# A change to a kernel

A Trainium2 kernel in Tile. Each change is traced through the code before it is run; then its result is given, and at the end why.

## The inputs

From the reference program:

~~~python
D_MODEL = 1024
BATCH = 1
SEQ = 256
DEPTH = 2
GRID_W = 64
CTX_LEN = 256
N_Q_HEADS = 8
N_KV_HEADS = 2
GQA_GROUP = N_Q_HEADS // N_KV_HEADS
HEAD_DIM = 64
ATTN_W = N_Q_HEADS * HEAD_DIM
KV_W = N_KV_HEADS * HEAD_DIM
ROPE_THETA = 10000.0
Q_BLOCK = 128
ATTN_SCALE = HEAD_DIM ** -0.5
CHUNK = 128
SG_GROUPS = 4
SG_GROUP_W = 128
SG_W = SG_GROUPS * SG_GROUP_W
FT_GROUPS = 4
FT_GROUP_W = 128
FT_W = FT_GROUPS * FT_GROUP_W
N_BRANCH = 3
BRANCH_W = 512
OFF_Q = 0
OFF_K = OFF_Q + ATTN_W
OFF_V = OFF_K + KV_W
OFF_U = OFF_V + KV_W
OFF_SGV = OFF_U + SG_W
OFF_FT = OFF_SGV + SG_W
OFF_GATE = OFF_FT + FT_W
IN_W = OFF_GATE + N_BRANCH * D_MODEL
D_FF = 2816
N_EXPERTS = 8
TOP_K = 2
D_FF_EXPERT = 3584
N_DENSE = (DEPTH + 1) // 2
N_MOE = DEPTH // 2
DEEPNORM_ALPHA = (2 * DEPTH) ** 0.25
DEEPNORM_BETA = (8 * DEPTH) ** -0.25
LN_EPS = 1e-6
RMS_EPS = 1e-6
kernel_name = "hybrid_gated_attn_sgmlp_fourier_moe_dit"
_drawn_inputs = setup_inputs
def setup_inputs(seed: int = 0) -> dict:
    key = jax.random.key(seed)
    ks = jax.random.split(key, 24)
    def nrm(k, shape, scale):
        return jax.random.normal(k, shape, jnp.float32) * scale
    d = D_MODEL
    col_scale = jnp.ones((IN_W,), jnp.float32).at[OFF_V:OFF_V + KV_W].set(DEEPNORM_BETA)
    return {
        'x': nrm(ks[0], (BATCH, SEQ, d), 1.0),
        'c': nrm(ks[1], (BATCH, d), 1.0),
        'ctx': nrm(ks[2], (BATCH, CTX_LEN, d), 1.0),
        'c_ctx': nrm(ks[3], (d,), 1.0),
        'w_mod': nrm(ks[4], (DEPTH, d, 6 * d), d ** -0.5),
        'b_mod': nrm(ks[5], (DEPTH, 6 * d), 0.02),
        'w_in': nrm(ks[6], (DEPTH, d, IN_W), d ** -0.5) * col_scale,
        'q_norm': 1.0 + nrm(ks[7], (DEPTH, HEAD_DIM), 0.02),
        'k_norm': 1.0 + nrm(ks[8], (DEPTH, HEAD_DIM), 0.02),
        'sg_w': nrm(ks[9], (DEPTH, SG_GROUPS, CHUNK, CHUNK), CHUNK ** -0.5),
        'sg_b': 1.0 + nrm(ks[10], (DEPTH, SG_GROUPS, CHUNK), 0.02),
        'w_branch': nrm(ks[11], (DEPTH, N_BRANCH, BRANCH_W, d), BRANCH_W ** -0.5),
        'w_out': nrm(ks[12], (DEPTH, d, d), d ** -0.5 * DEEPNORM_BETA),
        'ln1_g': 1.0 + nrm(ks[13], (DEPTH, d), 0.02),
        'ln1_b': nrm(ks[14], (DEPTH, d), 0.02),
        'ln2_g': 1.0 + nrm(ks[15], (DEPTH, d), 0.02),
        'ln2_b': nrm(ks[16], (DEPTH, d), 0.02),
        'ffn_w_gate': nrm(ks[17], (N_DENSE, d, D_FF), d ** -0.5),
        'ffn_w_up': nrm(ks[18], (N_DENSE, d, D_FF), d ** -0.5 * DEEPNORM_BETA),
        'ffn_w_down': nrm(ks[19], (N_DENSE, D_FF, d), D_FF ** -0.5 * DEEPNORM_BETA),
        'router': nrm(ks[20], (N_MOE, d, N_EXPERTS), d ** -0.5),
        'exp_w_gate': nrm(ks[21], (N_MOE, N_EXPERTS, d, D_FF_EXPERT), d ** -0.5),
        'exp_w_up': nrm(ks[22], (N_MOE, N_EXPERTS, d, D_FF_EXPERT), d ** -0.5 * DEEPNORM_BETA),
        'exp_w_down': nrm(ks[23], (N_MOE, N_EXPERTS, D_FF_EXPERT, d), D_FF_EXPERT ** -0.5 * DEEPNORM_BETA),
    }
def setup_inputs(seed=0):
    import zlib
    import numpy as np
    out = dict(_drawn_inputs(seed))
    spreads = {}
    factors = {'ctx': 8.0, 'b_mod': 3.443, 'q_norm': 38.826, 'k_norm': 38.886, 'sg_b': 24.69}
    for name, (base, spread) in spreads.items():
        noise = np.random.default_rng([zlib.crc32(name.encode()), seed]).standard_normal(out[name].shape)
        drawn = base * np.exp(spread * noise) if base else spread * noise
        out[name] = __import__('jax').numpy.asarray(drawn.astype(out[name].dtype))
    for name, factor in factors.items():
        out[name] = (out[name] * factor).astype(out[name].dtype)
    return out
~~~

## The kernel

This version passes the check below. Parts that the changes do not touch are left out, as marked.

~~~python
from collections import deque
from contextlib import ExitStack, contextmanager
from itertools import islice
import concourse.bass as bass
import concourse.tile as tile
from concourse import mybir
from concourse.bass import ds
F32 = mybir.dt.float32
F32R = mybir.dt.float32r
BF = mybir.dt.bfloat16
I32 = mybir.dt.int32
AF = mybir.ActivationFunctionType
OP = mybir.AluOpType
AX = mybir.AxisListType
D = 1024
T = 256
FF = 2816
FE = 3584
NE = 8
EPS = 1e-6
ALPHA = 4.0 ** 0.25
DEPTH = 2
# ... lines 23 to 29 stand in the diff
    'au0123456 bp ad0123456 bu0123456 cp bd0123456 cu0123456 dp cd0123456 du0123456 dd0123456',
)
U_FT, U_SGV, U_U, U_Q, U_KV, U_GATE = 0, 2, 4, 6, 8, 9
MOD_GROUPS = ((0, 2), (1, 3), (4, 5), (6, 8), (7, 9), (10, 11))
class Act:
    def __init__(self, hi=None, lo=None):
        self.h, self.l = hi or [], lo or []
    def parts(self, kt, b):
        i, j = divmod(kt, 4)
        s = slice(b * 128, (b + 1) * 128)
        return self.h[i][:, j, s], self.l[i][:, j, s] if self.l else None
class Joint:
    def __init__(self):
        self.h, self.l = [], []
    def parts(self, kt, b):
        i, j = divmod(kt, 2)
        s = slice(b * 128, (b + 1) * 128)
        return self.h[i][:, j, s], self.l[i][:, j, s]
class Pair:
    def __init__(self, kind):
        self.kind, self.flat, self.aT, self.sums, self.work, self.done = kind, {}, {}, None, {}, 0
        self.shared = self.py = None
        self.small = (False, kind == 'mixed')
class Mixed:
    def __init__(self, first, second):
        self.first, self.second = first, second
    def parts(self, kt, i):
        if i:
            return self.second[:, kt, :], None
        return self.first[:, 0, kt, :], self.first[:, 1, kt, :]
class Side:
    def __init__(self, gen):
        self.gen, self.done, self.result = gen, False, None
    def step(self):
        if not self.done:
            try:
                next(self.gen)
            except StopIteration as e:
                self.done, self.result = True, e.value
def ahead(gen, n):
    q = deque()
    for item in gen:
        q.append(item)
        if len(q) > n:
            yield q.popleft()
    yield from q
def mixer_units(l, s):
    inu = lambda u, n=512: [(('w_inu', l, u + i), n) for i in range(n // 256)]
    one = lambda u: [(('w_inu', l, u), 512)]
    P = one(U_FT) + one(U_SGV) + one(U_FT + 1) + one(U_SGV + 1) + inu(U_U) + inu(U_Q)
    if s == 'L':
        P += inu(U_KV, 256) * 2
    gate = lambda n, hh: inu(U_GATE + (n * 2 + hh) * 2)
    branch = lambda n, hh: [(('w_branchu', l, n, hh), 512)]
    for n in (2, 1):
        for hh in range(2):
            P += gate(n, hh) + branch(n, hh)
    P += gate(0, 0) + gate(0, 1) + branch(0, 0) + branch(0, 1)
    return P + [(('w_outu', l, u), 512) for u in range(4)]
def ffn_units():
    f = lambda a, b, n=512: [(('ffnu', u), n) for u in range(a, b)]
    up = lambda c: f(4 * c, 4 * c + 4) if c < 5 else f(20, 22, 256)
    last = up(5) + f(30, 33, 1024)
    return up(0) + up(0) + up(1) + f(22, 26) + up(2) + up(3) + f(26, 30) + up(4) + last + last
class Net:
    def __init__(self, ctx, tc, I, O):
        self.tc, self.nc, self.I, self.O = tc, tc.nc, I, O
        self.side, self.slow, self.ticks, self.slow_every = deque(), deque(), 0, 3
        self.rate, self.credit = 1.0, 0.0
        pool = lambda name, **k: ctx.enter_context(tc.tile_pool(name=name, **k))
        self.const = pool("const", bufs=1)
        self.t4p = pool("t4", bufs=18)
        self.t2p = pool("t2", bufs=7)
        self.u2p = pool("u2", bufs=4)
        self.smp = pool("sm", bufs=16)
        self.xp = pool("xp", bufs=4)
        self.psum = [tc.tile_pool(name=n, bufs=b, space=bass.MemoryType.PSUM)
                     for n, b in (("ps", 4), ("sd", 2), ("pt", 2))]
        self.ps, self.sd, self.pt = (p.__enter__() for p in self.psum)
        self.dram = pool("dr", bufs=1, space=bass.MemoryType.DRAM)
# ... lines 110 to 113 left out
    def kt4(self, shape, dt=F32):
        return self.mixc.tile(shape, dt, name="kt4", tag="kt4", bufs=2)
    def g4(self, shape, dt=F32):
        return self.g4p.tile(shape, dt, name="g4", tag="g4")
    def u2(self, shape, dt=F32):
        return self.u2p.tile(shape, dt, name="u2", tag="u2")
# ... lines 120 to 122 left out
        return self.ps.tile(list(shape), dt, name="mm", tag="mm")
# ... lines 124 to 126 left out
        return self.pt.tile(list(shape), dt, name="tr", tag="tr")
# ... lines 128 to 170 left out
    def mm3(self, out, a, w, first, last):
        (ah, al), (wh, wl) = a, w
        mm = self.nc.tensor.matmul
        mm(out, ah, wh, start=first, stop=False)
        mm(out, ah, wl, start=False, stop=False)
        mm(out, al, wh, start=False, stop=last)
# ... lines 177 to 186 left out
                    hi = self.hip.tile([128, a2, n], F32R, name="hi", tag="hi")
# ... lines 188 to 191 left out
        w, o, hi, lo = next(self.stream)
# ... lines 193 to 198 left out
    def linear(self, act, units, n, outs, k0=0, first=True, last=True):
        a = 2048 // n
        nk = a * len(units)
        for u, what in enumerate(units):
            for _ in range(2):
                o, hi, lo = self.half(what)
                for b, out in outs:
                    for j in range(hi.shape[1]):
                        kt = u * a + o + j
                        self.mm3(out, act.parts(k0 + kt, b), (hi[:, j, :], lo[:, j, :]),
                                 first and kt == 0, last and kt == nk - 1)
# ... lines 210 to 253 left out
        nc, I, c = self.nc, self.I, self.const
# ... lines 255 to 279 left out
        nc, I, c = self.nc, self.I, self.mixc
# ... lines 281 to 290 left out
        hi = c.tile([128, 2, 128], F32R, name="dch")
# ... lines 292 to 298 left out
    def layer_consts(self, l):
        nc, I, c = self.nc, self.I, self.mixc
# ... lines 301 to 304 left out
        self.sgb = c.tile([128, 4], F32, name="sgb", bufs=2)
        nc.sync.dma_start(self.sgb, I['sg_bT'][l])
        self.gn, self.tab = {}, {}
        for w in ('q', 'k'):
            g = c.tile([128, 64], F32, name=w + "g", bufs=2)
            nc.sync.dma_start(g, I[w + '_norm'][l].partition_broadcast(128))
            t = c.tile([128, 2, 2, 64], F32, name=w + "tab", bufs=2)
# ... lines 312 to 318 left out
    def g_mod(self, l, g, acc=None, load=None):
        nc, I = self.nc, self.I
# ... lines 321 to 344 left out
        mc = self.const.tile([128, 2, 2, 4], F32, name=f"mc{g}", bufs=2)
# ... lines 346 to 380 left out
    def g_modulate(self, act, tiles, l, s, which, t4=None, kind=None):
# ... lines 382 to 406 left out
        ps = [self.mmps((128, n)) for _ in range(2)]
# ... lines 408 to 434 left out
        ps = self.zcols(l, act, U_KV, 256)
# ... lines 436 to 466 left out
        ps = self.zcols(l, act, U_Q)
# ... lines 468 to 538 left out
        py = None
# ... lines 540 to 552 left out
    def g_sgv(self, gs):
# ... lines 554 to 556 left out
        for b in range(2):
            g = gs[b]
# ... lines 559 to 603 left out
    def g_fourier(self, fh, fl):
# ... lines 605 to 608 left out
        for g in range(0, 6, 2):
            if g < 4:
                p = self.sdps((128, 2, 256))
                for i in range(2):
                    gs = slice((g + i) * 128, (g + i + 1) * 128)
                    for b in range(2):
                        self.mm3(p[:, i, :], (fh[:, b, gs], fl[:, b, gs]), self.dl[b], b == 0, b == 1)
# ... lines 616 to 634 left out
        ps = self.zcols(l, act, U_GATE + (n * 2 + hh) * 2)
# ... lines 636 to 639 left out
    def out_kept(self, aT, ps, w, b, u):
        for o, hi, lo in (k[1:] for k in w if k[0] == u):
            for j in range(2):
                self.mm3(ps[b][u % 2], aT.parts(4 * (u // 2) + o + j, b), (hi[:, j, :], lo[:, j, :]),
# ... lines 644 to 658 left out
    def residual_half(self, x, hh, p, gate, alpha, sums=None):
# ... lines 660 to 662 left out
        nc.vector.tensor_mul(t, p, gate[:, s])
# ... lines 664 to 683 left out
    def mixer(self, l, s, act, kv_c=None, early=None):
        nc, I = self.nc, self.I
        self.rate = (1.9, 1.85, 1.95)[2 * l + (s == 'C')]
        zf, zv = ([self.mmps() for _ in range(2)] for _ in range(2))
        lin = lambda u, z, k: self.linear(act, [('w_inu', l, u + k)], 512, list(enumerate(z)), k0=4 * k,
                                          first=k == 0, last=k == 1)
# ... lines 690 to 704 left out
        gs = []
        for b in range(2):
            g = self.u2([128, 4, 128])
            nc.scalar.activation(g, zv[b].rearrange("p (g d) -> p g d", d=128), AF.Gelu_apprx_tanh)
            gs.append(g)
        sv = self.spawn(self.g_sgv(gs))
        ps = self.zcols(l, act, U_U)
# ... lines 712 to 742 left out
        ps = [[self.mmps() for _ in range(2)] for _ in range(2)]
# ... lines 744 to 749 left out
        for u in range(4):
            if u == 2:
                self.need(tr)
            self.linear(aT, [('w_outu', l, u)], 512, [(b, ps[b][u % 2]) for b in range(2)],
                        k0=4 * (u // 2), first=u < 2, last=u >= 2)
        return [self.finish(s, ps, rows)]
    def ffn(self, sL, sC):
        nc, I = self.nc, self.I
        acts, aT = {'L': self.need(sL)}, Joint()
        def up(c, ss):
# ... lines 760 to 766 left out
            gs = []
            for w in range(2):
# ... lines 769 to 785 left out
                for g, p in enumerate(z):
                    if w == 0:
                        a = self.u2([128, 2, 256])
                        nc.scalar.activation(a, p, AF.Silu)
                        gs.append(a)
                    else:
                        nc.vector.tensor_mul(gs[g], gs[g], p)
            t0 = 2 * (c % 2)
            for g, a in enumerate(gs):
# ... lines 795 to 800 left out
        def down(p):
            for hh in range(2):
                ps = [self.mmps() for _ in range(4)]
                for k in range(2):
                    self.linear(aT, [('ffnu', 22 + 4 * p + 2 * hh + k)], 512, list(enumerate(ps)), k0=4 * k,
                                first=k == 0, last=k == 1)
                for i, s in enumerate('LC'):
                    for b in range(2):
                        self.residual_half(self.x[s][b], hh, ps[2 * i + b], rows[s], ALPHA if p == 0 else 1.0)
            aT.h.clear()
            aT.l.clear()
# ... lines 812 to 818 left out
        down(0)
        up(2, 'LC')
        up(3, 'LC')
        down(1)
# ... lines 823 to 825 left out
        def last(s):
# ... lines 827 to 831 left out
            for k in range(3):
                for _ in range(2):
                    o, hi, lo = self.half(('ffnu', 30 + k))
                    kt = 2 * k + o
                    for b in range(2):
                        for hh in range(2):
                            c = slice(hh * 512, (hh + 1) * 512)
                            self.mm3(ps[b][hh], aT.parts(kt, b + 2 * (s == 'C')), (hi[:, 0, c], lo[:, 0, c]),
# ... lines 840 to 842 left out
        return last
    def moe_consts(self):
        nc, I, c = self.nc, self.I, self.moec
# ... lines 846 to 851 left out
        self.iota = {'whole': it[:, 0:3:2], 'mixed': it[:, 0:2], 'tiny': it[:, 3:5]}
# ... lines 853 to 857 left out
        self.before = ld('before', [128, 2, 8, 8])
# ... lines 859 to 862 left out
    def last_out(self, aT, rows, ps, w):
# ... lines 864 to 909 left out
        last = turn(0, xn0)
        with self.tc.issue_after(last.ins):
# ... lines 912 to 934 left out
        mm = nc.tensor.matmul
# ... lines 936 to 961 left out
        valid = self.sm([128, 6, 2])
        V.tensor_reduce(valid.rearrange("p a b -> p (a b)"), a, op=OP.add, axis=AX.X)
        ld = self.sm([128, 6])
        V.tensor_tensor(ld, ef[:, :, 0], ef[:, :, 1], op=OP.not_equal)
        self.ldb = c.tile([128, 6], I32, name="ldb")
        V.tensor_mul(self.ldb, ld, valid[:, :, 1])
        few, k = self.sm([128, 2, 8]), self.sm([128, 2])
        for i, most in ((0, 64.5), (1, 32.5)):
            V.scalar_tensor_tensor(few[:, i, :], p[:, 16:24], most, a[:, 2 * STATIC_PAIRS - 3 + i, :],
                                   op0=OP.is_gt, op1=OP.mult)
        V.tensor_reduce(k[:, 0:1], few.rearrange("p a b -> p (a b)"), op=OP.add, axis=AX.X)
        self.kind = c.tile([128, 1], I32, name="kind")
        V.scalar_tensor_tensor(self.kind, ld[:, 0:1], 2.0, k[:, 0:1], op0=OP.mult, op1=OP.add)
        gid = self.t2([128, 2, 8])
        V.scalar_tensor_tensor(gid, ib[:, None, :].to_broadcast([128, 2, 8]), 128.0,
                               p[:, 0:16].rearrange("p (b e) -> p b e", b=2), op0=OP.mult, op1=OP.add)
        for k in range(2):
            t = self.t2([128, 2, 8])
            V.scalar_tensor_tensor(t, rank, float(k), gid, op0=OP.is_equal, op1=OP.mult)
            V.tensor_reduce(self.gms[:, 0, k, :], t, op=OP.add, axis=AX.X)
        return L, rank, valid
    def choices(self, L, rank, valid, j0):
        nc, c = self.nc, self.moec
        V = nc.vector
        np_ = self.sm([128, 1])
        V.tensor_reduce(np_, valid[:, :, 0], op=OP.add, axis=AX.X)
        V.tensor_scalar_max(self.npairs, np_, float(STATIC_PAIRS))
        ms = self.sm([128, 2, 2])
        for k in range(2):
            t = self.sm([128, 2, 8])
            V.scalar_tensor_tensor(t, rank, float(k), L, op0=OP.is_equal, op1=OP.mult)
            V.tensor_reduce(ms[:, k, :], t, op=OP.add, axis=AX.X)
        d = self.sm([128, 2])
        V.tensor_sub(d, ms[:, 1, :], ms[:, 0, :])
        ex = self.sm([128, 2])
        nc.scalar.activation(ex, d, AF.Exp)
        V.tensor_scalar_add(d, ex, 1.0)
        V.reciprocal(self.gate[:, 0, :], d)
        V.tensor_mul(self.gate[:, 1, :], ex, self.gate[:, 0, :])
        for j in set(range(1, STATIC_PAIRS + 1)) - {j0}:
            V.tensor_scalar_add(self.gms[:, j], self.gms[:, 0], -256.0 * j)
    def long(self, shape, dt):
        if self.nlong == self.longs:
            return self.t4(shape, dt)
        self.nlong += 1
        return self.longp.tile(shape, dt, name="long", tag="long", bufs=self.longs)
    def g_pair_prep(self, gm, t4=None, kind='whole'):
        nc = self.nc
        iota = self.iota[kind]
        G = []
        for b in range(2):
            t = self.t2([128, 2, 128])
            nc.vector.tensor_scalar(t, iota, gm[:, 0, b:b + 1], None, op0=OP.is_equal)
            g = self.gp.tile([128, 256], F32R, name="G", tag="G", bufs=4)
            nc.vector.scalar_tensor_tensor(g.rearrange("p (a t) -> p a t", a=2), iota, gm[:, 1, b:b + 1], t,
                                           op0=OP.is_equal, op1=OP.add)
            G.append(g)
        n = 128 if kind == 'tiny' else 256
        def gathered(kt2):
            p = self.trps([128, 2, n])
            for m in range(2):
                c = slice((2 * kt2 + m) * 128, (2 * kt2 + m + 1) * 128)
                for b in range(2):
                    for i in range(2):
                        nc.tensor.matmul(p[:, m, :], self.xs[b][i][:, c], G[b][:, :n], start=b + i == 0,
                                         stop=b + i == 2)
            return p
        if kind == 'tiny':
            act = self.t4([128, 8, 128])
            for kt2 in range(4):
                self.modulated(act[:, 2 * kt2:2 * kt2 + 2, :], gathered(kt2), 1, 'L', 1, kt2)
                yield
            return act, G
        act = Act()
        yield from self.g_modulate(act, gathered, 1, 'L', 1, t4, kind)
        return act, G
    def g_pair_gates(self, gm, G, tiny=False):
        nc = self.nc
        V = nc.vector
        p = self.trps([128, 2, 256], F32R)
# ... lines 1042 to 1048 stand in the diff
        for i in range(3):
            V.tensor_scalar(ge[i], gm.rearrange("p k b -> p (k b)"), 128.0 * i, None, op0=OP.is_ge)
        gc = self.sm([128, 2, 2])
        for i in range(2):
            t = self.sm([128, 4])
# ... lines 1054 to 1064 stand in the diff
                    for b in range(2):
                        nc.tensor.matmul(p[:, i, :], G[b][:, h * 128:(h + 1) * 128], gs[:, i, b, :],
                                         start=h + b == 0, stop=h + b == 2)
            for i in range(2):
                s = slice(64 * i, 64 * i + 64)
                V.tensor_reduce(gate[s, 0:1], p[s, i, :], op=OP.add, axis=AX.X)
            yield
            return GT, gate
        for i in range(2):
            for b in range(2):
                nc.tensor.matmul(p[:, i, :], G[b][:, i * 128:(i + 1) * 128], gs[:, i, b, :], start=b == 0, stop=b == 1)
        V.tensor_reduce(gate, p, op=OP.add, axis=AX.X)
        yield
        return GT, gate
    def scatter(self, ys, GT, alpha, b, hh, sums=None):
        p = self.mmps()
        if 'tiny' in ys:
            for k in range(2):
                self.nc.tensor.matmul(p, GT[:, hh, b * 128:(b + 1) * 128], ys['tiny'][k], start=k == 0, stop=k == 1)
        else:
            for i in range(2):
                for k in range(2):
                    self.nc.tensor.matmul(p, GT[:, i, b * 128:(b + 1) * 128], ys[i, hh][k],
                                          start=i + k == 0, stop=i + k == 2)
        self.residual_half(self.x['L'][b], hh, p, self.m5, alpha, sums)
    def g_scatter(self, ys, GT, alpha):
        for hh in range(2):
            for b in range(2):
                self.scatter(ys, GT, alpha, b, hh)
                yield
    def g_final(self, ys, GT, alpha, g, beta):
        nc = self.nc
        sums = [self.sm([128, 2]) for _ in range(2)]
        for hh in range(2):
            for b in range(2):
                self.scatter(ys, GT, alpha, b, hh, sums[b])
            yield
        nm = [self.stats_by_sum(self.x['L'][b], sums[b]) for b in range(2)]
        for b in range(2):
            nmu, r = nm[b]
            y = self.t4([128, 1024])
            for hh in range(2):
                s = slice(hh * 512, (hh + 1) * 512)
                nc.vector.scalar_tensor_tensor(y[:, s], self.x['L'][b][:, s], nmu, g[:, s], op0=OP.add, op1=OP.mult)
            for hh in range(2):
                s = slice(hh * 512, (hh + 1) * 512)
                nc.vector.scalar_tensor_tensor(y[:, s], y[:, s], r, beta[:, s], op0=OP.mult, op1=OP.add)
                nc.sync.dma_start(self.O['out'][0, b * 128:(b + 1) * 128, s], y[:, s])
            yield
    def pair_regs(self, j):
        nc = self.nc
        jj = slice(j, j + 1) if isinstance(j, int) else ds(j, 1)
        ex = [nc.sync.value_load(self.ei[0:1, i, jj], min_val=0, max_val=NE - 1) for i in range(2)]
        return ex, {k: getattr(nc, k).value_load(self.ldb[0:1, jj], min_val=0, max_val=1)
                    for k in ('sync', 'scalar', 'vector')}
    def expert_halves(self, plan, one=None, tiny=()):
        nc = self.nc
        regs = {} if one is None else {0: ([one], None)}
        singles = deque(u for j, u in plan if j == 0) if one is not None else ()
        kept = {}
        def parts(u, rs, rv=None):
            n = 512 if u < 56 else 1024
            hi = self.hip.tile([128, 1024 // n, n], F32R, name="hi", tag="hi")
            lo = self.lop.tile([128, 1024 // n, n], F32R, name="lo", tag="lo")
            hf, lf = (a.rearrange("p a n -> p (a n)") for a in (hi, lo))
            nc.scalar.activation(hf, rs, AF.Copy)
            nc.vector.tensor_sub(lf, rs if rv is None else rv, hf.bitcast(F32))
            return hi, lo
        for j, u in plan:
            key = j if isinstance(j, int) else 'loop'
            if key not in regs:
                regs[key] = self.pair_regs(j)
            ex, ldb = regs[key]
            if one is not None and j == 0:
                if u not in kept:
                    raw = self.rawp.tile([128, 2, 1024], F32, name="rp", tag="rp")
                    us = [singles.popleft() for _ in range(min(2, len(singles)))]
                    assert us[0] == u
                    for i, v in enumerate(us):
                        nc.sync.dma_start(raw[:, i, :], self.I['expu'][ds(ex[0], 1), v].squeeze(0))
                    kept.update((v, raw[:, i, :]) for i, v in enumerate(us))
                hi, lo = parts(u, kept.pop(u))
# ... lines 1147 to 1149 left out
            raw = self.rawp.tile([128, 2, 1024], F32, name="rp", tag="rp")
            for i in range(2):
                nc.sync.dma_start(raw[:, i, :], self.I['expu'][ds(ex[i], 1), u].squeeze(0),
                                  **({'cond': ldb['sync']} if i and j not in tiny else {}))
            if j in tiny:
                yield from ((i, raw[:, i, :], None) for i in range(2))
                continue
            yield 0, *parts(u, raw[:, 0, :])
            yield 1, *parts(u, *(raw[:, ds(ldb[k], 1), :].squeeze(1) for k in ('scalar', 'vector')))
    def gate_up_one(self, P, c):
        nc = self.nc
        gs = []
        for w in range(2):
# ... lines 1163 to 1175 left out
            for g in range(2):
                if w == 0:
                    t = self.u2([128, 2, 256])
                    nc.scalar.activation(t, z[g], AF.Silu)
                    gs.append(t)
                else:
                    nc.vector.tensor_mul(gs[g], gs[g], z[g])
        P.aT[c] = act = Act()
        self.act_tiles(act)
        def split():
            for g in range(2):
                self.split(act.h[0][:, 2 * g:2 * g + 2, :], act.l[0][:, 2 * g:2 * g + 2, :], gs[g])
# ... lines 1188 to 1190 left out
    def gate_up(self, P, c):
        nc = self.nc
        zs = []
        for w in range(2):
            z = [self.mmps() for _ in range(2)]
            zs.append(z)
            for k in range(0, 8, 2):
                yield
                for i, hi, lo in islice(self.stream, 2):
                    for m in range(2):
                        self.mm3(z[i], P.act.parts(k + m, i), (hi[:, m, :], lo[:, m, :]), k + m == 0, k + m == 7)
                    self.tick()
            if w == 0:
                gs = []
                for i in range(2):
                    t = self.u2([128, 512])
                    nc.scalar.activation(t, z[i], AF.Silu)
                    gs.append(t)
        for i in range(2):
            nc.vector.tensor_mul(gs[i], gs[i], zs[1][i])
        P.flat[c] = self.spawn_first(self.g_turned(gs))
# ... lines 1212 to 1215 left out
    def mm_item(self, P, i, out, x, w, first, last):
        if P.small[i]:
            self.nc.tensor.matmul(out, x[0], w[0], start=first, stop=False)
            self.nc.tensor.matmul(out, x[0], w[1], start=False, stop=last)
        else:
            self.mm3(out, x, w, first, last)
# ... lines 1222 to 1225 left out
    def gate_up_mixed(self, P, c):
        nc = self.nc
        gs = []
        def item(z):
# ... lines 1230 to 1233 left out
            gs.append(t)
        def gate(z):
            yield from item(z)
            nc.scalar.activation(gs[0][0:64], gs[0][0:64], AF.Silu)
        def up(z, a, b):
# ... lines 1239 to 1243 left out
            nc.vector.tensor_mul(gs[0][0:64], gs[0][0:64], gs[1][0:64])
            yield
            p = self.trps([128, 4, 1, 64])
            for k in range(4):
                nc.tensor.transpose(p[:, k, 0, :], gs[0][0:64, k * 128:(k + 1) * 128], self.ident[0:64, 0:64])
            self.split_halves(b, p)
            return a, b
        for w in range(2):
            self.settle(P)
            z = [self.mmps() for _ in range(2)]
            for k in range(0, 8, 2):
                yield
                for i, hi, lo in islice(self.stream, 2):
                    for m in range(2):
                        kt = k + m
                        self.mm_item(P, i, z[i], P.act.parts(kt, i), (hi[:, m, :], lo[:, m, :]), kt == 0, kt == 7)
                    self.tick()
            if w == 0:
                g = self.u2([128, 512])
                nc.scalar.activation(g, z[0], AF.Silu)
                P.flat[c] = self.spawn_first(gate(z[1]))
# ... lines 1265 to 1301 left out
    def down_tiny(self, P, cs):
        if P.py is None:
            P.py = self.mmps()
        for c in cs:
            for k in range(4):
                yield
                if k == 0:
                    self.need(P.flat.pop(c))
                    t = P.aT.pop(c)[:, c % 4]
                h, q = divmod(k, 2)
                raws = [r for _, r, _ in islice(self.stream, 2)]
                for i in range(2):
                    x = t[:, q, 64 * i + 32 * h:64 * i + 32 * h + 32]
                    for hh in range(2):
                        o = 64 * i + 32 * hh
                        self.nc.tensor.matmul(P.py[o:o + 32, :], x, raws[i][:, hh * 512:(hh + 1) * 512],
                                              start=c + k == 0, stop=c + k == 9)
                self.tick()
                self.tick()
        return P.py
    def g_turned(self, gs):
        t = self.t4([128, 4, 256])
        for b in range(2):
            p = self.trps()
            for c in range(4):
                self.tr(p[:, c, :], gs[b][:, c * 128:(c + 1) * 128])
# ... lines 1328 to 1344 left out
    def down(self, P, cs, last=False):
        py = [[self.mmps() for _ in range(2)] for _ in range(2)]
        parts = {}
        def prepare(c):
            parts[c] = self.spawn_first(self.g_parts(P, c) if P.kind in ('whole', 'mixed') else
                                        self.after([P.flat.pop(c)]))
        prepare(cs[0])
        for n, c in enumerate(cs):
            for k in range(4):
                yield
                if k == 0:
                    self.need(parts[c])
                    if n + 1 < len(cs):
                        prepare(cs[n + 1])
                    act = P.aT.pop(c)
                split = last and c == cs[-1] and k >= 2
                if split and k == 3:
                    continue
                units = list(islice(self.stream, 4)) if split else islice(self.stream, 2)
                for hs in ((0,), (1,)) if split else ((0, 1),):
                    for m, (i, hi, lo) in enumerate(units):
                        kt = k + m // 2
                        for hh in hs:
                            s = slice(hh * 512, (hh + 1) * 512)
                            x, w = act.parts(kt, i), (hi[:, 0, s], lo[:, 0, s])
                            first, end = n == 0 and kt == 0, c == cs[-1] and kt == 3
                            self.mm_item(P, i, py[i][hh], x, w, first, end)
                        self.tick()
        return py
    def partial(self, P, py):
        nc = self.nc
        if P.kind == 'tiny':
            return
        first = P.sums is None
        if first:
            P.sums = [self.t4([128, 1024]) for _ in range(2)]
        for i in range(2):
            for hh in range(2):
                s = P.sums[i][:, hh * 512:(hh + 1) * 512]
                if first:
                    nc.scalar.activation(s, py[i][hh], AF.Copy)
                else:
                    nc.vector.tensor_add(s, s, py[i][hh])
    def weighed(self, P, py):
        nc = self.nc
        GT, gate = self.need(P.gates)
        if P.kind == 'tiny':
            y = self.t4([128, 2, 512], F32R)
            nc.scalar.activation(y[:, 0, :], py, AF.Copy, scale=gate[:, 0:1])
            nc.vector.scalar_tensor_tensor(y[:, 1, :], py, gate[:, 0:1], y[:, 0, :].bitcast(F32),
                                           op0=OP.mult, op1=OP.subtract)
            return {'tiny': (y[:, 0, :], y[:, 1, :])}, GT
        if P.sums is not None:
            self.partial(P, py)
        ys = {}
        for hh in range(2):
            for i in range(2):
                y = self.t4([128, 2, 512], F32R)
                yh, yl = y[:, 0, :], y[:, 1, :]
                v = py[i][hh] if P.sums is None else P.sums[i][:, hh * 512:(hh + 1) * 512]
                nc.scalar.activation(yh, v, AF.Copy, scale=gate[:, i:i + 1])
                nc.vector.scalar_tensor_tensor(yl, v, gate[:, i:i + 1], yh.bitcast(F32),
                                               op0=OP.mult, op1=OP.subtract)
                ys[i, hh] = (yh, yl)
        return ys, GT
    def start_pair(self, prep, gm, kind='whole'):
        P = Pair(kind)
        P.act, G = self.need(prep)
        P.gates = self.spawn(self.g_pair_gates(gm, G, kind == 'tiny'))
        return P
    def moe(self, logits):
        nc, c = self.nc, self.moec
        gms = self.gms
        routed = self.route(logits)
        self.npairs = c.tile([128, 1], I32, name="npairs")
        self.gate = c.tile([128, 2, 2], F32, name="gate")
        self.m5 = c.tile([128, 1024], F32, name="m5")
        first = nc.sync.value_load(self.ei[0:1, 0, 0:1], min_val=0, max_val=NE - 1)
        for p in reversed(self.psum):
            p.__exit__(None, None, None)
        kind = nc.values_load(self.kind[0:1, 0:1], min_val=0, max_val=3)
        with self.tc.If(kind < 1) as cmp:
            with self.tc.block(schedule_with_timeline_sim=True), self.weight_pools(5, 5, 0):
                self.experts(routed, SCHEDULE[0], first, True)
        with cmp.Else():
            with self.tc.If(kind < 2) as cmp2:
                with self.tc.block(schedule_with_timeline_sim=True), self.weight_pools(5, 4, 3):
                    self.experts(routed, SCHEDULE[1], first)
            with cmp2.Else():
                with self.tc.block(schedule_with_timeline_sim=True), self.weight_pools(5, 4, 0):
                    self.experts(routed, SCHEDULE[2])
        g = c.tile([128, 2, 2], F32, name="gidv")
        nc.vector.tensor_copy(g, gms[:, STATIC_PAIRS])
        n = nc.values_load(self.npairs[0:1, 0:1], min_val=STATIC_PAIRS, max_val=MAX_PAIRS)
        with self.weight_pools(5, 4, 0), self.tc.For_i(STATIC_PAIRS, n) as it:
            self.stream = ahead(self.expert_halves([(it, u) for u in range(84)]), 2)
            P = self.start_pair(self.spawn(self.g_pair_prep(g)), g)
            for x in range(7):
                deque(self.gate_up(P, x), 0)
            rows = [self.row(self.I[r][1]) for r in ('ln2_g', 'ln2_b')]
            ys, GT = self.weighed(P, self.need(Side(self.down(P, list(range(7)), True))))
            self.need(self.spawn(self.g_final(ys, GT, 1.0, *rows)))
            nc.vector.tensor_scalar_add(g, g, -256.0)
    @contextmanager
    def weight_pools(self, raw, split, long):
        with ExitStack() as ctx:
            pool = lambda name, bufs: ctx.enter_context(self.tc.tile_pool(name=name, bufs=bufs))
            self.rawp, self.hip, self.lop = pool("rawp", raw), pool("whi", split), pool("wlo", split)
# ... lines 1453 to 1458 stand in the diff
        nc, gms = self.nc, self.gms
        kinds = {0: 'whole' if one is None else 'one'}
        if small:
            kinds.update({STATIC_PAIRS - 2: 'mixed', STATIC_PAIRS - 1: 'tiny'})
        work = {'whole': self.gate_up, 'one': self.gate_up_one, 'mixed': self.gate_up_mixed, 'tiny': self.gate_up_tiny}
        def prep(j):
            kind = kinds.get(j, 'whole')
            return self.g_pair_prep(gms[:, j], None if j else self.long, 'whole' if kind == 'one' else kind)
        order = [[('abcd'.index(w[0]), w[1], [int(x) for x in w[2:]]) for w in t.split('+')]
                 for t in schedule.split()]
        j0 = order[0][0][0]
        if j0:
            nc.vector.tensor_scalar_add(gms[:, j0], gms[:, 0], -256.0 * j0)
        preps = {j0: Side(prep(j0))}
        self.need(preps[j0])
        self.choices(*routed, j0)
        def m5():
            self.gate_row(1, 1, 'L', self.m5)
            yield
        self.slow.append(Side(m5()))
        self.rate = 1.0
        span = {'u': (0, 8), 'g': (0, 4), 'h': (4, 8)}
        def units(j, w, cs):
            return [56 + 4 * c + k for c in cs for k in range(4)] if w == 'd' else \
                [8 * c + k for c in cs for k in range(*span[w])]
        def merged(parts):
            us = [units(*p) for p in parts]
            return [(i, u) for _, i, u in sorted(((k + 0.5) / len(v), i, u) for i, v in enumerate(us)
                                                 for k, u in enumerate(v))]
        def up(P, w, cs):
            for c in cs:
                if c not in P.work:
                    P.work[c] = work[P.kind](P, c)
                    next(P.work[c])
                for _ in range(*span[w]):
                    yield
                    next(P.work[c], None)
            if w in 'uh' and cs[-1] == 6:
                P.act = P.shared = None
        steps = [t for t in order if t[0][1] != 'p']
        self.stream = ahead(self.expert_halves([(t[i][0], u) for t in steps for i, u in merged(t)], one,
                                               [j for j in kinds if kinds[j] == 'tiny']), 2)
        pairs, sc, alpha = {}, None, ALPHA
        for n, parts in enumerate(order):
            if parts[0][1] == 'p':
                preps[parts[0][0]] = self.spawn(prep(parts[0][0]))
                continue
            last = n == len(order) - 1
            rows = [self.row(self.I[r][1]) for r in ('ln2_g', 'ln2_b')] if last else None
            gens = []
            self.tight = len(parts) > 1 and any(p[1] == 'd' for p in parts)
            for j, w, cs in parts:
                if j not in pairs:
# ... lines 1512 to 1518 stand in the diff
                j, w, cs = parts[i]
                try:
                    next(gens[i])
                    continue
                except StopIteration as e:
                    py = e.value
                if w != 'd':
                    continue
                P = pairs[j]
                P.done += len(cs)
                if P.done < 7:
                    self.partial(P, py)
                    continue
                ys, GT = self.weighed(P, py)
                sc = self.spawn(self.g_final(ys, GT, alpha, *rows) if last else self.g_scatter(ys, GT, alpha))
                alpha = 1.0
                del pairs[j], P
        self.need(sc)
        for w in list(self.side) + list(self.slow):
            self.need(w)
        self.side.clear()
        self.slow.clear()
    def run(self, upto=99):
        tc = self.tc
        self.mc, self.gd = {}, {}
        rawpool = tc.tile_pool(name="raw", bufs=4)
        g4pool = tc.tile_pool(name="g4", bufs=2)
        mixpool = tc.tile_pool(name="mixc", bufs=1)
        hipool = tc.tile_pool(name="whi", bufs=4)
        lopool = tc.tile_pool(name="wlo", bufs=4)
        pools = (hipool, lopool, rawpool, g4pool, mixpool)
        self.hip, self.lop, self.rawp, self.g4p, self.mixc = (p.__enter__() for p in pools)
        self.setup()
        self.stream = ahead(self.halves(mixer_units(0, 'L') + mixer_units(0, 'C') + ffn_units() +
                                        mixer_units(1, 'L')), 2)
        self.load_x('L')
        self.mod_bias()
        nL = Side(self.g_norm(self.x['L']))
        self.need(nL)
        xT = []
        for kt2 in range(4):
            t = self.t2([128, 2, 256])
            self.nc.scalar.activation(t, self.x_turned(nL.result, kt2), AF.Copy)
            xT.append(t)
        self.need(Side(self.g_mod(0, 0)))
        hL = Act()
        mL = Side(self.g_modulate(hL, lambda k: xT[k], 0, 'L', 0))
        for _ in range(2):
            mL.step()
        def load(src):
            w = [self.t4([128, 2, 512]) for _ in range(2)]
            for i in range(2):
                self.nc.sync.dma_start(w[i].rearrange("p a n -> p (a n)"), src[:, i * 1024:(i + 1) * 1024])
            return w
        modB = Side(self.g_mod(0, 1, self.sdps, load))
        calls = []
        def early():
            calls.append(1)
            if len(calls) == 1:
                modB.step()
                modB.step()
                def rest():
                    self.need(modB)
                    yield
                    self.need(mL)
                self.side.append(Side(rest()))
            elif len(calls) == 2:
                self.need(modB)
                self.need(mL)
            else:
                self.load_x('C')
                self.mix_consts()
                self.layer_consts(0)
                calls.append(self.modulate([], 0, 'C', 0))
                self.spawn_slow(self.g_mod(0, 2))
        wL = self.mixer(0, 'L', hL, lambda: self.kv(0, self.need(calls[-1]), 'C'), early)
        hC = calls[-1].result
        ms = [self.spawn_slow(self.g_mod(0, g)) for g in (3, 4, 5)]
        sL = self.modulate(wL + ms[:2], 0, 'L', 1, self.slow)
        wC = self.mixer(0, 'C', hC)
# ... lines 1599 to 1603 left out
        last = self.ffn(sL, sC)
        wL = last('L')
# ... lines 1606 to 1608 left out
        wC = last('C')
# ... lines 1610 to 1617 left out
        with ExitStack() as ctx:
            pool = lambda name, bufs: ctx.enter_context(tc.tile_pool(name=name, bufs=bufs))
            self.moec = pool("moec", 1)
            self.gp = pool("gp", 2)
# ... lines 1622 to 1627 left out
def host_arrays(inputs):
# ... lines 1629 to 1702 left out
    tiny = np.full((2, 2, 2, 32), -1e6, f)
    for h in range(2):
        tiny[h, :, h] = t[:, 0, :32]
    out['iota'] = np.tile(np.concatenate([it, tiny.reshape(2, 128)])[None], (128, 1, 1))
# ... lines 1707 to 1716 left out
    I = {k: nc.dram_tensor("in_" + k, a.shape, mybir.dt.from_np(a.dtype), kind="ExternalInput").ap()
         for k, a in arrays.items()}
# ... lines 1719 to 1724 left out
~~~

## The check

Each version is built for the chip and then run in the instruction-level simulator with its race detector on. The run must end, and the outputs must be finite and agree with the reference within bounds. A version can fail by a data race, a semaphore race, a deadlock, NaN or inf, wrong values, a read of memory that it has not written, or a refusal by the build. The simulator fills memory that was never written with NaN and refuses most reads of bytes that still belong to an earlier tile. Tile gives a tile its slot at its first write; tiles of one tag take their slots in the order in which the code first writes them, while other ready work may be reordered; a deadlock over slots is found when the kernel is built.

## Change 1, to the kernel above

~~~diff
--- before.py
+++ after.py
@@ -23,7 +23,7 @@
 STATIC_PAIRS = 4
 MAX_PAIRS = 6
 SCHEDULE = (
-    'bu0123456 cp ap bd0123456 cu01+au0 cu23+au1 cu4 cu56+ad01 dp cd0123456+au2 du0123+au34 du456+ad234 '
+    'bu01 dp bu23456+du0 cp ap bd0123456 cu01+au0 cu23+au1 cu4 cu56+ad01 cd0123456+au2 du123+au34 du456+ad234 '
     'dd0123+au56 dd45+ad56 dd6',
     'au0 bp au1 bu012 ad01 bu345 au2 bu6 cp bd0123456 au3 cu01 ad23 cu234 au4 cu56 dp cd0123456 au5 du0 '
     'ad45 du123 au6 du45 ad6 du6 dd0123456',
@@ -1042,7 +1042,7 @@
         for i in range(2):
             for b in range(2):
                 nc.tensor.transpose(p[:, i, b * 128:(b + 1) * 128], G[b][:, i * 128:(i + 1) * 128], self.identr)
-        GT = self.gp.tile([128, 2, 256], F32R, name="GT", tag="GT")
+        GT = (self.tinyp if tiny else self.gp).tile([128, 2, 256], F32R, name="GT", tag="GT")
         nc.scalar.activation(GT, p.bitcast(F32), AF.Copy)
         yield
         ge = [self.sm([128, 4]) for _ in range(3)]
@@ -1054,11 +1054,11 @@
             V.tensor_sub(t, ge[i], ge[i + 1])
             V.tensor_mul(t, t, self.gate.rearrange("p k b -> p (k b)"))
             V.tensor_add(gc[:, i, :], t[:, 0:2], t[:, 2:4])
-        gs = self.gp.tile([128, 2, 2, 2], F32R, name="gs", tag="gs")
+        gs = self.gp.tile([128, 2, 2, 2], F32R, name="gs", tag="gs", bufs=3)
         V.tensor_copy(gs[:, :, :, 0], gc)
         V.tensor_sub(gs[:, :, :, 1], gc, gs[:, :, :, 0].bitcast(F32))
         p = self.trps([128, 2, 2])
-        gate = self.gp.tile([128, 2], F32, name="gslot", tag="gslot")
+        gate = self.gp.tile([128, 2], F32, name="gslot", tag="gslot", bufs=3)
         if tiny:
             for i in range(2):
                 for h in range(2):
@@ -1453,6 +1453,7 @@
             self.ps, self.pt = (ctx.enter_context(self.tc.tile_pool(name=n, bufs=b, space=bass.MemoryType.PSUM))
                                 for n, b in (("ps", 6), ("pt", 2)))
             self.tight = False
+            self.tinyp = None if long else pool("tinyp", 1)
             self.longp, self.nlong, self.longs = pool("long", 1) if long else None, 0, long
             yield
     def experts(self, routed, schedule, one=None, small=False):
@@ -1512,7 +1513,7 @@
                     pairs[j] = self.start_pair(preps.pop(j), gms[:, j], kinds.get(j, 'whole'))
                 tiny = pairs[j].kind == 'tiny'
                 g = up(pairs[j], w, cs) if w != 'd' else \
-                    self.down_tiny(pairs[j], cs) if tiny else self.down(pairs[j], cs, last)
+                    self.down_tiny(pairs[j], cs) if tiny else self.down(pairs[j], cs, last and len(parts) == 1)
                 next(g)
                 gens.append(g)
             for i, _ in merged(parts):
~~~

### Trace

1. Hunks in order.
 - `SCHEDULE[0]`: `dp` moves to just after `bu01`, and chunk `du0` joins `bu23456`. The later `du0123` becomes `du123`. This touches t4, t2, u2, PSUM and tag `G`.
 - `GT` of the tiny pair: pool `tinyp` instead of `gp`, [128,2,256] F32R, 2 KiB.
 - `gs` and `gslot` get `bufs=3`.
 - `weight_pools`: `tinyp` is opened unless `long`.
 - `down` receives `last and len(parts) == 1`.

2. Does the new string still cover each chunk once? a: up 0,1,2,34,56; down 01,234,56. b: up 01,23456; down 0 to 6. c: up 01,23,4,56; down 0 to 6. d: up 0,123,456; down 0123,45,6. Each `P.done` reaches 7. `order[0][0][0]` is still 1, so `j0` is unchanged. The first completion is b with `ALPHA`, the last is d. Complete.

3. Are the inputs of `dp` written that early? `gms[:, 3]` comes from `for j in set(range(1, STATIC_PAIRS + 1)) - {j0}`, in `choices`, and `self.gate` is written there too. Both precede the step loop. `preps.pop(3)` follows `dp` with no ticks between; `self.need(prep)` in `start_pair` completes it.

4. Tag `G` has 4 slots, two per prep. First writes are now b, d, c, a. b's gates are spawned when b starts, and d's when `bu23456+du0` starts, before `cp` and `ap`. c takes b's two slots, a takes d's two. The releasing reads are queued ahead and need no later G, so this closes.

5. Tag `GT` in `gp`, 2 slots: b, c, a. d would have been a long-lived holder, but `(self.tinyp if tiny else self.gp)` gives it the sole `tinyp` slot. a takes b's slot after b's scatter, which is spawned at the end of `bd0123456`, before a starts. `gslot`, 3 slots: b, d, c, then a in b's place, whose last reader is `weighed`. `gs` is read only inside its own gates. No cycle.

6. Can `tinyp` be None when used? Only `small=True` sets kind 'tiny', and that branch opens `weight_pools(5, 5, 0)`. The `long` branch never sees tiny. In the other two openings the pool simply has no tile.

7. Space. Branch 0: raw 5 x 8 = 40 KiB, hi 20, lo 20, tinyp 2: 82 KiB. Branch 1: 40 + 16 + 16 + three long tiles of 4 KiB = 84 KiB, and it fitted. `gp` grows by one 32-byte `gs` slot and one padded `gslot` slot, about 64 bytes, in every branch. The whole total cannot be formed from the printed lines.

8. t4, 18 slots. d now holds `act = self.t4([128, 8, 128])` and probably one chunk tile from `du0` (`gate_up_tiny` is left out). During `bu`: b act 4, flats up to 7, d 2 = 13. During `bd`, at chunk k: two chunks of parts 4, flats 5-k, d 2, plus a act of 4 and c's act, about 4: 19-k, over 18 only at first. Would that lock? The current chunk's parts were written before; its matmuls need no new t4 tile and release two slots, and each further chunk does the same.

9. The same at `cu56+ad01`: c's tiles, a's act and two a chunks, plus d's two. This is the tightest place. The a chunks are released by matmuls that wait on weights and PSUM, not on c's next t4 tile; at the end c's act is gone too. The mixed sizes stand in left-out lines, so only a possibility remains.

10. u2, 4 slots: tiny's gate tile stays across many of b's units, with two b tiles in use and two awaiting transposes. Those transposes go through a `trps` tile, which is copied to t4, and t4 has room (step 8). PSUM: b's two banks per half plus tiny's stay near the six `ps` buffers, and evacuation frees them in turn.

11. Stream: tiny units yield raw tiles, in the plan order of `merged`, and `merged(parts)` drives the consumption with the same order. The two agree for `bu23456+du0` (40 and 8 units). `regs[3]` is loaded earlier from `ei` and `ldb`, both written in `route`.

12. `last and len(parts) == 1`: every printed final step is single (`dd6`, `dd0123456`), so the flag is unchanged.

13. Weighing: the riskiest new access is d's long hold on t4 and `gslot`; the third `gslot` buffer and the t4-free release path of `down` close it. A pass is forecast, with a slot deadlock as the residual risk.

Verdict before the run: it passes the check (chance of passing: 75 in 100).

### Result

The version passed the check.

## Why change 1 passed

A near version deadlocked:

~~~text
DeadlockException: Deadlock detected!
Tile GT_13492 (needed by I-13493, InstActivation from kernel.py::1046) is waiting for a slot of tag 'GT' (without tag= or offset=, a tile's tag is its name) of pool 'gp' (bufs=2); all of that tag's slots are held by GT_11262, GT_13423.
Tile gslot_13523 (needed by I-13528, InstTensorReduce from kernel.py::1076) is waiting for a slot of tag 'gslot' (without tag= or offset=, a tile's tag is its name) of pool 'gp' (bufs=2); all of that tag's slots are held by gslot_11283, gslot_13460.
[cut]
~~~

From that version to this one:

~~~diff
--- before.py
+++ after.py
@@ -1043,5 +1043,5 @@
             for b in range(2):
                 nc.tensor.transpose(p[:, i, b * 128:(b + 1) * 128], G[b][:, i * 128:(i + 1) * 128], self.identr)
-        GT = self.gp.tile([128, 2, 256], F32R, name="GT", tag="GT")
+        GT = (self.tinyp if tiny else self.gp).tile([128, 2, 256], F32R, name="GT", tag="GT")
         nc.scalar.activation(GT, p.bitcast(F32), AF.Copy)
         yield
@@ -1055,9 +1055,9 @@
             V.tensor_mul(t, t, self.gate.rearrange("p k b -> p (k b)"))
             V.tensor_add(gc[:, i, :], t[:, 0:2], t[:, 2:4])
-        gs = self.gp.tile([128, 2, 2, 2], F32R, name="gs", tag="gs")
+        gs = self.gp.tile([128, 2, 2, 2], F32R, name="gs", tag="gs", bufs=3)
         V.tensor_copy(gs[:, :, :, 0], gc)
         V.tensor_sub(gs[:, :, :, 1], gc, gs[:, :, :, 0].bitcast(F32))
         p = self.trps([128, 2, 2])
-        gate = self.gp.tile([128, 2], F32, name="gslot", tag="gslot")
+        gate = self.gp.tile([128, 2], F32, name="gslot", tag="gslot", bufs=3)
         if tiny:
             for i in range(2):
@@ -1454,4 +1454,5 @@
                                 for n, b in (("ps", 6), ("pt", 2)))
             self.tight = False
+            self.tinyp = None if long else pool("tinyp", 1)
             self.longp, self.nlong, self.longs = pool("long", 1) if long else None, 0, long
             yield
~~~

The place most easily broken is the gates of pair a. `dp` and `du0` now start the tiny pair d early, and its last reads come only after `dd6`, through `self.weighed` and `g_final`. First writes of `GT` and `gslot` therefore run b, d, c, a, with c and a both starting at `cu01+au0`. With two slots, c can take b's slot after b's scatter, but a finds only d and c as holders.

The near run shows this: GT_13492 waits on GT_11262 and GT_13423, and gslot_13523 on gslot_11283 and gslot_13460. The close ids 13423 and 13492 are likely c and a, and the older 11262 is likely d. d's scatter comes after the `self.weighed` that reads a's gates, so d's slots cannot free in time. c's scatter comes before that in the code, so waiting for c is no cycle by itself. But a's waiting gates hold two `trps` tiles, one read by the activation into `GT` and one by the reduce into `gslot`, and `pt` has two buffers. c's remaining up work needs `trps` tiles too, so c likely never reaches its scatter; the message is cut before it could show this last link.

Here `(self.tinyp if tiny else self.gp)` takes d out of the `GT` rotation, leaving b, c, a on two slots with a reusing b's. `bufs=3` on `gslot` holds b, d, c, and a reuses b's. `tinyp` exists in the only branch with a tiny pair, `weight_pools(5, 5, 0)`. The old schedule started d after `au2` and c's down pass, so two slots were enough. The deciding rule, slots given at first write and a deadlock found at build, is the checker's stated rule, and the message shows it.

On a chip. No chip run of this version is shown, and a pass in the simulator leaves that open.

The trace in hindsight. The forecast was right. Step 5 decided it: with d in `tinyp`, `GT` rotates b, c, a, and the third `gslot` buffer lets a wait only for b. Step 6 supports it by showing that `tinyp` is present wherever a tiny pair is made. Steps 8 to 10 rested partly on left-out lines: the tiny and mixed up passes and the size of the mixed act. The pass settles the doubts of steps 8 and 9 over t4 slots, step 10 over u2 and PSUM, and step 7 over space, for this build only. Step 13 named `gslot` and t4 but left out `GT`, which step 5 had covered.

To carry over. When a schedule starts one pair earlier but finishes it last, list the first writes of each per-pair tag in the new order and count how many holders are still live when the next pair needs its slot.
